# A change to a kernel

A Trainium2 kernel in raw Bass. Each change is traced through the code before it is run; then its result is given, and at the end why.

## The inputs

From the reference program:

~~~python
D_MODEL = 1024
BATCH = 1
SEQ = 512
DEPTH = 1
D_MIX = D_MODEL
ATT_HEADS = 8
ATT_HEAD_DIM = 64
ATT_WIDTH = ATT_HEADS * ATT_HEAD_DIM
DILATED_PATTERNS = ((128, 1), (512, 4), (2048, 16))
Q_BLOCK = 128
ROPE_THETA = 10000.0
GLA_HEADS = 4
GLA_KEY_DIM = 64
GLA_VAL_DIM = 128
GLA_KEY_WIDTH = GLA_HEADS * GLA_KEY_DIM
GLA_VAL_WIDTH = GLA_HEADS * GLA_VAL_DIM
GLA_GATE_RANK = 16
GLA_GATE_NORMALIZER = 16.0
GLA_CHUNK = 64
IN_SPLITS = (ATT_WIDTH, ATT_WIDTH, ATT_WIDTH, GLA_KEY_WIDTH, GLA_KEY_WIDTH,
             GLA_VAL_WIDTH, GLA_VAL_WIDTH, GLA_GATE_RANK)
D_IN = sum(IN_SPLITS)
N_EXPERTS = 32
TOP_K = 4
D_FF = D_MODEL
SWIGLU_LIMIT = 7.0
SWIGLU_ALPHA = 1.702
MOE_BLOCK = 128
NORM_EPS = 1e-6
N_MOD = 6
CHUNK = 64
D_MIX_2 = D_MODEL
D_POOL = D_MIX_2 // 2
POOL_WINDOWS = (2, 4, 8, 16)
N_POOL_GROUPS = len(POOL_WINDOWS)
POOL_GROUP = D_POOL // N_POOL_GROUPS
D_RWKV = D_MIX_2 - D_POOL
RWKV_HEAD = 64
N_RWKV_HEADS = D_RWKV // RWKV_HEAD
DECAY_LORA = 64
def setup_inputs(seed=0):
    out = dict(first_inputs(seed))
    for name, value in second_inputs(seed + 1).items():
        if name != "x":
            out[name + "_2"] = value
    return out
def setup_inputs(seed=0):
    import zlib
    import numpy as np
    out = dict(_drawn_inputs(seed))
    spreads = {}
    factors = {'b_gate_up': 6.79,
     'b_down': 8.0,
     'g_post_ffn': 3.218,
     'pool_scale_2': 3.828,
     'a0_2': 3.377,
     'k_k_2': 7.205,
     'k_a_2': 2.739,
     'gn_gain_2': 3.206,
     'gn_bias_2': 7.855}
    for name, (base, spread) in spreads.items():
        noise = np.random.default_rng([zlib.crc32(name.encode()), seed]).standard_normal(out[name].shape)
        drawn = base * np.exp(spread * noise) if base else spread * noise
        out[name] = __import__('jax').numpy.asarray(drawn.astype(out[name].dtype))
    for name, factor in factors.items():
        out[name] = (out[name] * factor).astype(out[name].dtype)
    return out
~~~

## The kernel

This version passes the check below. Parts that the changes do not touch are left out, as marked.

~~~python
from contextlib import ExitStack
import numpy as np
import concourse.bass as bass
from concourse import mybir
F32 = mybir.dt.float32
F32R = mybir.dt.float32r
I32 = mybir.dt.int32
U32 = mybir.dt.uint32
ALU = mybir.AluOpType
ACT = mybir.ActivationFunctionType
AX = mybir.AxisListType
P = 128
S = 512
NT = S // P
D = 1024
KT = D // P
# ... lines 17 to 24 left out
QUARTERS = 4
EXTRA = (S * TOPK) // (SLOTS + 1)
NBLK = NE + EXTRA
PLACES = -(-S // SLOTS)
# ... lines 29 to 38 left out
PART = CHUNK // QUARTERS
# ... lines 40 to 115 left out
        self.sem, self.n = sem, 0
# ... lines 117 to 126 left out
        self.sb = lambda n, s, dt=F32, at=None: (at or ctx).enter_context(nc.sbuf_tensor(n, s, dt))
        self.sem = lambda n: ctx.enter_context(nc.semaphore(n))
# ... lines 129 to 137 left out
        def sem(name):
            own.append(self.nc.alloc_semaphore(name))
            return own[-1]
# ... lines 141 to 146 left out
def persistent(k):
    k.x = k.sb("x", [P, NT, D])
# ... lines 149 to 166 left out
def stage_front(k, front):
    nc, d = k.nc, k.d
    k.gate2 = k.sb("gate2", [P, D], at=front)
    k.mod = k.sb("mod", [P, 4, D], at=front)
# ... lines 171 to 180 left out
    HEAD = D // WB
    ROWS = 4 * D // WB
# ... lines 183 to 187 left out
    with ExitStack() as ctx:
        sb = lambda n, s, dt=F32: k.sb(n, s, dt, at=ctx)
        sem = k.stage_semaphores(ctx)
# ... lines 191 to 195 left out
        gain = sb("gain", [P, D])
# ... lines 197 to 205 left out
        normed = lambda t: k.proj[:, t, D:2 * D]
        turned = lambda q: k.proj[:, q // 2, D_IN - D + q % 2 * S:D_IN - D + (q % 2 + 1) * S]
# ... lines 208 to 300 left out
        with nc.Block() as block:
# ... lines 302 to 331 left out
            def _(act):
                act.dma_start(k.sq[:], d["square"][:, 0:NSQ, :]).then_inc(sq_in, 16)
                act.wait_ge(mod_zero, 1)
                act.dma_start(flat(k.mod[0:1]), d["b_mod"][:, 2 * D:]).then_inc(bias_in, 16)
# ... lines 336 to 343 left out
                act.activation(rstd[:], sumsq[:], ACT.Sqrt, scale=1.0 / D,
# ... lines 345 to 418 left out
                for t in range(NT):
                    for half in range(2):
                        act.wait_ge(x_turned, 2 * t + half + 1)
                        out = k.proj[:, 2 * half:2 * half + 2, D_IN - D:].rearrange("p a (b s) -> p a b s", b=2)
# ... lines 423 to 607 left out
            def _(dve):
# ... lines 609 to 617 left out
                def products(n, a, first):
# ... lines 619 to 633 left out
                    dve.sem_inc(products_done, 1)
                def scale_products(half):
                    for part in range(2):
                        products(items.index(("scale", half, part)), acc[:, half, :], None)
                    dve.sem_inc(scale_ready, 1)
                def row_products(b):
# ... lines 640 to 646 left out
                    dve.sem_inc(row_ready, 1)
# ... lines 648 to 682 left out
                def rotate(t):
# ... lines 684 to 694 left out
                    dve.sem_inc(rope_done, 1)
# ... lines 696 to 738 left out
def mixers(k, front):
# ... lines 740 to 757 left out
    k.w_out = k.sb("w_out", [P, KT, D], at=front)
    k.w_out_in = k.sem("w_out_in")
    with ExitStack() as ctx:
        sb = lambda n, s, dt=F32: k.sb(n, s, dt, at=ctx)
        sem = k.stage_semaphores(ctx)
# ... lines 763 to 810 left out
        with nc.Block() as block:
            @block.sync
            def _(sp):
# ... lines 814 to 816 left out
                sp.dma_start(d["expert_rows"].rearrange("(b p) n -> p b n", p=SLOTS)[:, NE:, :],
                             zeros[0:SLOTS, :].unsqueeze(1).broadcast_to([SLOTS, EXTRA, D])).then_inc(zeros_out, 16)
# ... lines 819 to 1025 left out
def stage_router(k, front):
    nc, d = k.nc, k.d
    with ExitStack() as ctx:
        sb = lambda n, s, dt=F32: k.sb(n, s, dt, at=ctx)
        sem = k.stage_semaphores(ctx)
        turned = k.catT
        h2 = sb("h2", [P, NT, D])
        scaled = sb("scaled", [P, D])
        junk = sb("router_junk", [P, D])
# ... lines 1035 to 1051 left out
        units = sb("units", [P, NE, PLACES])
# ... lines 1053 to 1083 left out
        with nc.Block() as block:
# ... lines 1085 to 1196 left out
            def _(act):
                def root(part, t):
                    chain(act.activation(rstd[:, part, t:t + 1], sumsq[:, part, t:t + 1], ACT.Sqrt,
                                         scale=1.0 / D, bias=k.eps[:, 0:1]))
# ... lines 1201 to 1206 left out
                def y_norm(t):
# ... lines 1208 to 1211 left out
                    act.sem_inc(y_sumsq, 1)
                def x_norm(t):
# ... lines 1214 to 1217 left out
                    act.sem_inc(x_sumsq, 1)
# ... lines 1219 to 1236 left out
            def _(dve):
                chain = k.dve_chain.on(dve)
                over_c = lambda ap: ap.unsqueeze(1).broadcast_to([P, TOPK, NE])
                def residual(t):
# ... lines 1241 to 1244 left out
                    dve.sem_inc(y_read, 1)
# ... lines 1246 to 1269 left out
                    chain(dve.tensor_tensor(past[:, :, 1:], ranked[:, t, :].unsqueeze(2).broadcast_to(
                        [P, TOPK, PLACES - 1]), edges[:, 1:].unsqueeze(1).broadcast_to(
                        [P, TOPK, PLACES - 1]), ALU.is_ge))
                    chain(dve.tensor_reduce(k.place[:, t, :], past[:, :, 1:], AX.X, ALU.add))
                    dve.scalar_tensor_tensor(k.inside[:, t, :], k.place[:, t, :], -float(SLOTS), ranked[:, t, :],
                                             ALU.mult, ALU.add)
                    chain(dve.scalar_tensor_tensor(code[:, t, :], indexf[:, t, 0:TOPK], float(PLACES),
                                                   k.place[:, t, :], ALU.mult, ALU.add))
                    if t >= 2:
                        dve.wait_ge(slots_ps, t - 1)
                    for c in range(TOPK):
                        dve.tensor_scalar(at_slot[:, t % 2, c, :], insides, k.inside[:, t, c:c + 1], None,
                                          ALU.is_equal)
                        ins = dve.tensor_scalar(at_code[t % 2][:, c, :], codes, code[:, t, c:c + 1],
                                                token[:, t:t + 1], ALU.is_equal, ALU.mult)
                    ins.then_inc(onehots_ready, 1)
                dve.wait_ge(o_root, 1)
                chain(dve.reciprocal(k.o_sums[:], k.o_sums[:]))
                for t in range(NT):
                    o = k.cat[:, t, :].rearrange("p (h n) -> p h n", h=HG)
                    scale = k.o_sums[:, t * HG:(t + 1) * HG].unsqueeze(2).broadcast_to([P, HG, DV])
                    dve.tensor_tensor(o, o, scale, ALU.mult).then_inc(cat_ready, 1)
                dve.wait_ge(x_in, 16)
                residual(0)
                make_h2(0)
                residual(1)
                make_h2(1)
                residual(2)
                make_h2(2)
                dve.wait_ge(const_in, 64)
                choose(0)
                residual(3)
                choose(1)
                make_h2(3)
                find_slots(0)
                choose(2)
                find_slots(1)
                choose(3)
                find_slots(2)
                find_slots(3)
                dve.memset(ones[:], 1.0)
                dve.wait_ge(total_ps, 1)
                total = total_bank[:, 0:NE]
                chain(dve.tensor_tensor(units[:], total.unsqueeze(2).broadcast_to([P, NE, PLACES]),
                                        edges.unsqueeze(1).broadcast_to([P, NE, PLACES]), ALU.is_gt))
                chain(dve.tensor_reduce(cnt[:, 0, :], units[:], AX.X, ALU.add))
                chain(dve.tensor_scalar(cnt[:, 0, :], cnt[:, 0, :], 1.0, None, ALU.max))
                chain(dve.tensor_tensor_scan(cnt[:, 1, :], ones[:], cnt[:, 0, :], 0.0, ALU.mult, ALU.add))
                dve.tensor_tensor(k.base[:], cnt[:, 1, :], cnt[:, 0, :], ALU.subtract)
                chain(dve.tensor_tensor(cmp[:, 0, :], cnt[:, 1, :], token[:, 0:1].broadcast_to([P, NE]),
                                        ALU.is_le))
                dve.tensor_reduce(col[:, 0:1], cmp[:, 0, :], AX.X, ALU.add)
                chain(dve.tensor_tensor(cmp[:, 1, :], cmp[:, 0, :], cnt[:, 0, :], ALU.mult))
                chain(dve.tensor_reduce(col[:, 2:3], cmp[:, 1, :], AX.X, ALU.add))
                dve.tensor_scalar(col[:, 0:1], col[:, 0:1], float(NE - 1), None, ALU.min)
                chain(dve.tensor_tensor(col[:, 3:4], token[:, 0:1], col[:, 2:3], ALU.subtract))
                dve.tensor_scalar(unit_lane[:], insides, col[:, 0:1], None, ALU.is_equal)
                chain(dve.tensor_scalar(col[:, 3:4], col[:, 3:4], float(PLACES - 1), None, ALU.min))
                dve.scalar_tensor_tensor(col[:, 1:2], col[:, 0:1], float(PLACES), col[:, 3:4], ALU.mult, ALU.add
                                         ).then_inc(plan_ready, 1)
                dve.tensor_scalar(k.table[:, ENDS:ENDS + NE], cnt[0:1, 1, :], -1.0, None, ALU.add)
                dve.tensor_copy(k.table[:, TABLE - 1:TABLE], cnt[0:1, 1, NE - 1:NE])
                dve.tensor_scalar(k.table[:, TABLE - 2:TABLE - 1], cnt[0:1, 1, NE - 1:NE], -1.0, None, ALU.add)
                dve.wait_ge(slots_ps, NT)
                dve.tensor_scalar(k.slots[:], k.bank(2)[:, 0:CODES], float(QUARTERS), token[:, NT:NT + 1], ALU.mult,
                                  ALU.add)
                dve.wait_ge(plan_ps, 1)
                dve.tensor_copy(k.lane[:], k.bank(5)[:, 2 * P:3 * P])
                dve.tensor_copy(k.table[:, 0:2 * P], k.bank(5)[0:1, 0:2 * P])
BY_DVE = (0, 1, 3, 4, 6, 8, 9, 11)
BY_ACT = (2, 5, 7, 10)
BLOCKS = STAGED // 2
def stage_experts(k):
    nc, d = k.nc, k.d
    with ExitStack() as ctx:
        sb = lambda n, s, dt=F32: k.sb(n, s, dt, at=ctx)
        sem = k.stage_semaphores(ctx)
        staging = sb("staging", [P, STAGED * CHUNK])
        ring = sb("ring", [P, RING, CHUNK - PART])
        bias = sb("bias", [P, 2, PART], F32R)
# ... lines 1350 to 1356 stand in the diff
        glu = sb("glu", [P, GLU])
        hT = sb("hiddenT", [P, 2, P])
        y = sb("y_rows", [P, D // QUARTERS])
        gsum = sb("gsum", [P, LINE])
        raw_bias = ring[:, RING - 1, 0:PART]
        hidden = glu
        raw_in = k.raw_in
        bias_in = sem("bias_in")
        bias_set = sem("bias_set")
        bias_high = sem("bias_high")
        bias_ready = sem("bias_ready")
        quarter_in = sem("quarter_in")
        pick_ready = sem("pick_ready")
        pick_used = sem("pick_used")
        slot_ready = sem("slot_ready")
        slot_seen = sem("slot_seen")
        rows_in = sem("rows_in")
# ... lines 1374 to 1380 stand in the diff
        dve_filled = sem("dve_filled")
        act_filled = sem("act_filled")
        chunk_done = sem("chunk_done")
        lin_ready = sem("lin_ready")
        glu_ready = sem("glu_ready")
        hidden_ready = sem("hidden_ready")
        turned_ps = sem("hidden_turned_ps")
        hT_ready = sem("hiddenT_ready")
        y_read = sem("expert_y_read")
        y_seen = sem("expert_y_seen")
        y_out = sem("expert_y_out")
        settled = sem("early_settled")
        gate_diff = sem("gate_diff")
        gate_exp = sem("gate_exp")
        def units_on(eng):
            return eng.value_load(k.table[0:1, TABLE - 1:TABLE], min_val=NE, max_val=NBLK)
        def expert_on(eng, i):
            return eng.value_load(k.table[0:1, bass.ds(i, 1)], min_val=0, max_val=NE - 1)
        def after(eng, sem, n):
            if not isinstance(n, int) or n > 0:
                eng.wait_ge(sem, n)
        def staged(i, e, c, first, size):
            if isinstance(i, int) and i == 0 and c < EARLY:
                return k.early_slab(c)[:, first:first + size]
            at = (e * (CHUNKS // 2) + c // 2) % BLOCKS
            if isinstance(at, int):
                at = (2 * at + c % 2) * CHUNK + first
                return staging[:, at:at + size]
            return staging[:, bass.ds(at * (2 * CHUNK) + (c % 2 * CHUNK + first), size)]
        def own_slot(m):
            return staging[:, m * CHUNK:(m + 1) * CHUNK]
        def filled(eng, i, pos):
            if pos in BY_ACT:
                eng.wait_ge(act_filled, i * len(BY_ACT) + (BY_ACT.index(pos) + 1))
            else:
                eng.wait_ge(dve_filled, i * len(BY_DVE) + (BY_DVE.index(pos) + 1))
        def store_of(n):
            return d["expert_rows"][bass.ds(n, SLOTS), :].rearrange("r (c n) -> c r n", c=QUARTERS)
        with nc.Block() as block:
            @block.sync
            def _(sp):
                up = lambda e, q: d["w_gate_up"][(e * KT + q) * P:(e * KT + q + 1) * P, :]
                down = lambda e, m: d["w_down"][(e * 4 + m) * P:(e * 4 + m + 1) * P, :]
                def free(c, last):
                    if c < KT:
                        sp.wait_ge(chunk_done, last * CHUNKS + (c + 1))
                    else:
                        sp.wait_ge(chunk_done, last * CHUNKS + (CHUNKS + c + 1))
                def arrived(m):
                    sp.wait_ge(raw_in[m % STAGED], 16 * (m // STAGED + 1))
                    sp.sem_inc(chunk_in, 1)
                for c in range(QUARTERS):
                    sp.dma_start(raw_bias[c * NE:(c + 1) * NE, :], d["b_gate_up"][:, c * PART:(c + 1) * PART]
                                 ).then_inc(bias_in, 16)
                sp.dma_start(quarter[:], d["quarters"]).then_inc(quarter_in, 16)
                for m in range(EARLY - AHEAD):
                    arrived(m)
                for m in range(EARLY, NE * CHUNKS):
                    e, c = m // CHUNKS, m % CHUNKS
                    old = m - STAGED
                    if old >= 0:
                        if old % CHUNKS == 0 or old == 0:
                            of = old // CHUNKS
                            last = sp.value_load(k.table[0:1, ENDS + of:ENDS + of + 1], min_val=0, max_val=NBLK - 1)
                        free(old % CHUNKS, last)
                    sp.dma_start(staging[:, m % STAGED * CHUNK:(m % STAGED + 1) * CHUNK],
                                 up(e, c) if c < KT else down(e, c - KT)).then_inc(raw_in[m % STAGED], 16)
                    arrived(m - AHEAD)
                for m in range(NE * CHUNKS - AHEAD, NE * CHUNKS):
                    arrived(m)
            @block.gpsimd
            def _(pool):
                units = units_on(pool)
                by_quarter = d["h2"].rearrange("t (c n) -> (t c) n", c=QUARTERS)
                def gather(i, out, at, done):
                    code = pool.value_load(k.table[0:1, bass.ds(i + P, 1)], min_val=0, max_val=CODES - 1)
                    pool.tensor_copy(slot[:, at:at + 1], k.slots[:, bass.ds(code, 1)]).then_inc(slot_ready, 1)
                    pool.wait_ge(slot_ready, i + 1)
                    pool.sem_inc(slot_seen, 1)
# ... lines 1460 to 1484 stand in the diff
                ident = k.sq[:, IDENT, :]
                def turn_rows(i, src=rows):
                    pe.wait_ge(rows_here, i + 1)
                    after(pe, rowsT_ready, i)
                    for b in range(2):
                        mm = pe.transpose(k.bank(6)[:, b * P:(b + 1) * P], src[:, b * P:(b + 1) * P], ident)
                    mm.then_inc(rows_ps, 1)
                def add_bias(i):
                    pe.wait_ge(pick_ready, i + 1)
                    first = not (isinstance(i, int) and i == 0)
                    if first:
                        pe.wait_ge(lin_ready, i)
                        pe.wait_ge(glu_ready, i)
                    for part in range(2):
                        mm = pe.matmul(k.bank(0), pick[:], bias[:, part, :], start=first and part == 0,
                                       stop=not first and part == 1, skip_group_check=True)
                    mm.then_inc(pick_used, 1)
                def up(i, e, qs=range(KT)):
                    first = isinstance(i, int) and i == 0
                    for q in qs:
                        if q == 0:
                            pe.wait_ge(rowsT_ready, i + 1)
                        filled(pe, i, q)
                        row = slice(q // 2 * SLOTS, (q // 2 + 1) * SLOTS)
                        for c in range(QUARTERS):
                            w = ring[:, q % RING, (c - 1) * PART:c * PART] if c else staged(i, e, q, 0, PART)
                            mm = pe.matmul(k.bank(0)[c * SLOTS:(c + 1) * SLOTS, :], rowsT[:, q % 2, row], w,
                                           start=first and q == 0, stop=not first and q == KT - 1,
                                           skip_group_check=True)
                        mm.then_inc(chunk_done, 1)
                def turn_hidden(i):
                    pe.wait_ge(hidden_ready, i + 1)
                    after(pe, hT_ready, i)
                    for b in range(2):
                        mm = pe.transpose(k.bank(2)[:, b * P:(b + 1) * P], hidden[:, b * P:(b + 1) * P], ident)
                    mm.then_inc(turned_ps, 1)
                def down(n, i, e):
                    for m in range(4):
                        if m == 0:
                            pe.wait_ge(hT_ready, n + 1)
                            after(pe, y_read, n)
                        filled(pe, i, KT + m)
                        for b in range(2):
                            for c in range(QUARTERS):
                                w = (ring[:, (KT + m) % RING, (c - 1) * PART + b * GLU:(c - 1) * PART + (b + 1) * GLU] if c
                                     else staged(i, e, KT + m, b * GLU, GLU))
                                mm = pe.matmul(k.bank(4)[c * SLOTS:(c + 1) * SLOTS, 0:GLU],
                                               hT[:, b, m * SLOTS:(m + 1) * SLOTS], w,
                                               start=(m == 0 and b == 0), stop=(m == 3 and b == 1))
                        mm.then_inc(chunk_done, 1)
                turn_rows(0, y)
                up(0, 0, range(0, KT // 2))
                turn_rows(1)
                up(0, 0, range(KT // 2, KT))
                pe.wait_ge(bias_ready, 1)
                add_bias(0)
                pe.wait_ge(chunk_done, KT)
                pe.sem_inc(chunk_done, CHUNKS - KT)
                pe.wait_ge(settled, EARLY)
                turn_hidden(0)
                turn_rows(2)
                add_bias(1)
                with pe.Fori(1, units) as i:
                    up(i, expert_on(pe, i))
                    down(i - 1, i, expert_on(pe, i - 1))
                    turn_hidden(i)
                    turn_rows(i + 2)
                    add_bias(i + 1)
                end = pe.value_load(k.table[0:1, TABLE - 2:TABLE - 1], min_val=NE - 1, max_val=NBLK - 1)
                pe.wait_ge(chunk_done, units * CHUNKS)
                pe.sem_inc(chunk_done, KT)
                down(end, units, NE - 1)
            @block.scalar
            def _(act):
                units = units_on(act)
                def fill(i, e, pos):
                    act.wait_ge(chunk_in, e * CHUNKS + (pos + 1))
                    after(act, chunk_done, i * CHUNKS + (pos - RING + 1))
                    act.activation(ring[:, pos % RING, :], staged(i, e, pos, PART, CHUNK - PART), ACT.Copy
                                   ).then_inc(act_filled, 1)
# ... lines 1565 to 1573 left out
                def rows_turned(i, done):
                    act.wait_ge(rows_ps, i + 1)
# ... lines 1576 to 1582 left out
                def store_y(n):
                    act.wait_ge(y_read, n + 1)
                    act.sem_inc(y_seen, 1)
                    act.dma_start(store_of(n * SLOTS), y[:]).then_inc(y_out, 16)
                act.sem_inc(y_out, 16)
# ... lines 1588 to 1597 left out
                act.sem_inc(act_filled, 1)
# ... lines 1599 to 1603 left out
                with act.Fori(1, units) as i:
# ... lines 1605 to 1614 left out
                act.wait_ge(act_filled, units * len(BY_ACT) + 1)
                act.sem_inc(act_filled, 2)
                fill(units, NE - 1, 10)
# ... lines 1618 to 1620 left out
                read_y(end, units * CHUNKS + CHUNKS)
                store_y(end)
                act.wait_ge(y_out, 16 * units + 16)
                act.sem_inc(y_seen, 1)
            @block.vector
            def _(dve):
                chain = k.dve_chain.on(dve)
                units = units_on(dve)
# ... lines 1629 to 1667 left out
                dve.sem_inc(dve_filled, 3)
# ... lines 1669 to 1674 left out
                with dve.Fori(1, units) as i:
# ... lines 1676 to 1689 left out
                dve.wait_ge(dve_filled, units * len(BY_DVE) + 2)
                dve.sem_inc(dve_filled, 3)
                for pos in (8, 9, 11):
                    fill(units, NE - 1, pos)
# ... lines 1694 to 1701 left out
                dve.wait_ge(chunk_done, units * CHUNKS)
# ... lines 1703 to 1732 left out
def stage_second(k):
# ... lines 1734 to 1755 left out
    choices.append(at(K_F - 4, TOPK * D).rearrange("p (c n) -> p c n", c=TOPK))
    b_down = at(V_F, D)[0:3 * NE, :]
    gate_split = at(G_A, NT * 3 * NE).rearrange("p (t m e) -> p t m e", t=NT, m=3)
    diag = at(V_F + 3, 2 * NT * P).rearrange("p (m n) -> p m n", n=P)
    with ExitStack() as ctx:
        sb = lambda n, s, dt=F32: k.sb(n, s, dt, at=ctx)
        sem = k.stage_semaphores(ctx)
# ... lines 1763 to 1836 left out
        with nc.Block() as block:
# ... lines 1838 to 1862 left out
            def _(pe):
                def low_rank(i, j, rows):
                    pe.matmul(side_bank(i), w_lora[rows, j * P:(j + 1) * P], z2[rows, LR_F, 1:S + 1],
# ... lines 1866 to 1953 left out
            def _(act):
                chain = k.act_chain.on(act)
                def acc_norm(t):
# ... lines 1957 to 1959 left out
                    act.activation(acc_rstd[:, t:t + 1], acc_sumsq[:, t:t + 1], ACT.Sqrt, scale=1.0 / D,
                                   bias=k.eps[:, 0:1]).then_inc(acc_root, 1)
                def x_norm(t):
# ... lines 1963 to 1965 left out
                    act.activation(rstd[:, t:t + 1], sumsq[:, t:t + 1], ACT.Sqrt, scale=1.0 / D,
# ... lines 1967 to 2226 left out
def stage_rwkv(k):
# ... lines 2228 to 2231 left out
    with ExitStack() as ctx:
        sb = lambda n, s, dt=F32: k.sb(n, s, dt, at=ctx)
        sem = k.stage_semaphores(ctx)
# ... lines 2235 to 2240 left out
        w_first = sb("w_out_2_first", [P, 4, D])
# ... lines 2242 to 2260 left out
        gain = spare[:, 0:D]
        normed = spare[:, D:2 * D].rearrange("p (a n) -> p a n", a=2)
        final = product[:].rearrange("p (a t) h n -> p a (t h n)", a=2)
        yb = k.beta
        junk = k.alpha[:].rearrange("p c j n -> p (c j n)")[:, 0:D]
# ... lines 2266 to 2268 left out
        kappa_of = lambda rows, j, c: k.kappa[rows, j, chunk(c)]
        rho_of = lambda rows, j, c: k.rho[rows, j, chunk(c)]
        beta_of = lambda rows, j, c: k.beta[rows, j, chunk(c)]
        alpha_of = lambda rows, j, c: k.alpha[rows, c, j, :]
# ... lines 2273 to 2332 left out
        with nc.Block() as block:
# ... lines 2334 to 2346 left out
            def _(pe):
# ... lines 2348 to 2376 left out
                def gather(t):
                    for m in range(4):
                        for half in range(2):
                            for side in range(2):
                                mm = pe.matmul(k.bank(2 * t + half)[halves[side], (4 + m) * CH:(5 + m) * CH],
                                               solveT[halves[half], t, m, side, :],
                                               p[halves[half], t, side, m, :], start=True, stop=True)
                    mm.then_inc(x_ps, 1)
                def by_chunk(out, left, right, t):
                    for h in range(HR):
                        for rows in halves:
                            mm = pe.matmul(out[rows, h * CH:(h + 1) * CH], left[rows, t, h, :], right(rows, t, h),
# ... lines 2389 to 2396 left out
                for t in range(NT):
# ... lines 2398 to 2415 left out
                    spread(2, product[:, 2 * (t % 2)],
                           lambda rows, m, half: heads(k.v_tok[:, t, :])[rows, head(m, half), :])
                    alpha_by_half(t)
                    pe.wait_ge(dve_read, 4 * t + 3)
                    by_chunk(k.bank(6), product[:, 2 * (t % 2) + 1:2 * (t % 2) + 2],
                             lambda rows, _, h: k.v_tok[rows, t, h * CH:(h + 1) * CH], 0).then_inc(prod_ps, 1)
# ... lines 2422 to 2428 left out
                for s in range(NL):
                    for t in range(NT):
# ... lines 2431 to 2433 left out
                        spread(t, level[:, t], lambda rows, m, half: solve[rows, t, m, half, :]).then_inc(p_ps, 1)
                    for t in range(NT):
                        pe.wait_ge(p_ready, NT * s + t + 1)
                        if s < NL - 1:
                            gather(t)
                        else:
                            for m in range(4):
                                for side in range(2):
                                    at = (2 * m + side) * CH
                                    for rows in halves:
                                        mm = pe.matmul(k.bank(2 * t)[rows, at:at + CH], p[rows, t, side, m, :],
                                                       solveT[rows, t, m, side, :], start=True, stop=True)
# ... lines 2446 to 2460 left out
                for t in range(NT):
                    pe.wait_ge(solved_low, t + 1)
                    pe.wait_ge(solved_high, t + 1)
                    for h in range(HR):
                        for rows in halves:
                            mm = pe.matmul(pairs(k.pp[t][rows, h * P:(h + 1) * P]), out_sa[rows, t, h, :],
                                           solved[rows, t, :, h, :], start=True, stop=True)
# ... lines 2468 to 2482 left out
                def outer(c, left, right, start, stop):
                    rows = halves[c % 2]
                    for h in range(HR):
                        mm = pe.matmul(k.bank(4 + c % 2)[halves[h % 2], h // 2 * CH:(h // 2 + 1) * CH],
                                       left[rows, c // 2, h * CH:(h + 1) * CH], right(rows, h),
# ... lines 2488 to 2490 left out
                def with_v(c):
                    outer(c, kappa_tok, lambda rows, h: k.v_tok[rows, c // 2, h * CH:(h + 1) * CH], True, False)
                def first_half(g, units):
                    t, n = g // 2, g % 2
                    for q in units:
# ... lines 2496 to 2503 left out
                for c in range(NCH):
# ... lines 2505 to 2521 left out
                    outer(c, beta_tok, lambda rows, h: sa[rows, h * CH:(h + 1) * CH], False, True
# ... lines 2523 to 2549 left out
            def _(act):
# ... lines 2551 to 2596 left out
                for t in range(NT):
                    act.wait_ge(sum_ready, t + 1)
                    chain(act.activation(junk, k.x[:, t, :], ACT.Square, accum_out=sumsq[:, t:t + 1]))
                    act.activation(rstd[:, t:t + 1], sumsq[:, t:t + 1], ACT.Sqrt, scale=1.0 / D,
                                   bias=k.eps[:, 0:1]).then_inc(final_root, 1)
            @block.vector
            def _(dve):
# ... lines 2604 to 2686 left out
                for c in range(NCH):
                    t, rows = c // 2, halves[c % 2]
                    dve.wait_ge(sa_ps, c + 1)
                    dve.tensor_tensor(by_parity(heads(sa[rows, :])), two_banks(0)[rows],
                                      by_parity(solved[rows, t, 0]), ALU.add).then_inc(sa_ready, 1)
# ... lines 2692 to 2697 left out
                    y = by_parity(heads(y_v[rows, t, :]))
                    dve.tensor_tensor(y, y, two_banks(1)[rows], ALU.add).then_inc(y_read, 1)
# ... lines 2700 to 2723 left out
def build(nc, dram):
    with ExitStack() as ctx:
# ... lines 2726 to 2736 left out
        k.gate2 = k.sb("gate2_back", [P, D])
# ... lines 2738 to 2743 left out
def packed_first_columns(a):
    parts = [a["c"], np.asarray(a["b_mod"]).reshape(-1)[0:2 * D], a["g_pre_mix"]]
    return np.ascontiguousarray(np.concatenate([np.asarray(v).reshape(-1, P) for v in parts]).T)
def kernel(**inputs):
# ... lines 2748 to 2750 left out
    arrays = {
# ... lines 2752 to 2754 left out
        "w_gate_up": a["w_gate_up"][0].reshape(NE, KT, P, QUARTERS, GLU, 2).transpose(
            0, 1, 2, 3, 5, 4).reshape(NE * KT * P, CHUNK),
        "w_down": a["w_down"][0].reshape(NE, 4, 2, P, QUARTERS, GLU).transpose(0, 1, 3, 4, 2, 5).reshape(
            NE * 4 * P, CHUNK),
        "b_gate_up": a["b_gate_up"][0].reshape(NE, QUARTERS, GLU, 2).transpose(0, 1, 3, 2).reshape(NE, QUARTERS * PART),
# ... lines 2760 to 2781 left out
    dram["out"] = nc.dram_tensor("out", [S, D], F32, kind="ExternalOutput").ap()
    dram["h2"] = nc.dram_tensor("h2_rows", [S, D], F32, kind="Internal").ap()
    dram["expert_rows"] = nc.dram_tensor("expert_rows", [NBLK * SLOTS, D], F32, kind="Internal").ap()
    dram["gate2"] = nc.dram_tensor("gate2_row", [1, D], F32, kind="Internal").ap()
    build(nc, dram)
    result = run_bass_kernel_spmd(nc, [sent], core_ids=[0])
    return result.results[0]["out"].reshape(1, S, D)
~~~

## The check

Each version is built for the chip and then run in the instruction-level simulator with its race detector on. The run must end, and the outputs must be finite and agree with the reference within bounds. A version can fail by a data race, a semaphore race, a deadlock, NaN or inf, wrong values, a read of memory that it has not written, or a refusal by the build. The simulator fills memory that was never written with NaN and refuses most reads of bytes that still belong to an earlier tile.

## Change 1, to the kernel above

~~~diff
--- before.py
+++ after.py
@@ -1350,7 +1350,6 @@
         quarter = sb("quarter", [P, P])
         pick = sb("pick", [P, P], F32R)
         slot = sb("slot", [P, LINE], I32)
-        landing = sb("rows_landing", [P, D // QUARTERS])
         rows = sb("rows", [P, D // QUARTERS])
         rowsT = sb("rowsT", [P, 2, P])
         lin = sb("lin", [P, GLU])
@@ -1374,7 +1373,6 @@
         first_in = [sem(f"first_rows{m}_in") for m in range(2)]
         rows_here = sem("rows_here")
         rows_free = sem("rows_free")
-        rows_moved = sem("rows_moved")
         rows_ps = sem("rows_ps")
         rowsT_ready = sem("rowsT_ready")
         chunk_in = sem("chunk_in")
@@ -1460,25 +1458,22 @@
                     pool.indirect_dma_start(
                         out=out[:], out_offset=None, in_=by_quarter,
                         in_offset=bass.IndirectOffsetOnAxis(ap=slot[:, at:at + 1], axis=0)).then_inc(done, 16)
-                def move_rows(i):
-                    pool.wait_ge(rows_in, 16 * i - 16)
-                    pool.wait_ge(rows_ps, i)
-                    pool.sem_inc(rows_free, 1)
-                    pool.tensor_copy(rows[:], landing[:]).then_inc(rows_here, 1)
-                    pool.wait_ge(rows_here, i + 1)
-                    pool.sem_inc(rows_moved, 1)
                 gather(0, y, 1, first_in[0])
                 gather(1, rows, 2, first_in[1])
-                gather(2, landing, 0, rows_in)
-                for m in range(2):
-                    pool.wait_ge(first_in[m], 16)
+                pool.wait_ge(first_in[0], 16)
+                pool.sem_inc(rows_here, 1)
+                pool.wait_ge(first_in[1], 16)
+                pool.sem_inc(rows_here, 1)
+                pool.wait_ge(rows_ps, 2)
+                pool.sem_inc(rows_free, 1)
+                gather(2, rows, 0, rows_in)
+                with pool.Fori(1, units) as i:
+                    pool.wait_ge(rows_in, 16 * i)
                     pool.sem_inc(rows_here, 1)
-                move_rows(2)
-                gather(3, landing, 0, rows_in)
-                with pool.Fori(1, units) as i:
-                    move_rows(i + 2)
-                    gather(i + 3, landing, 0, rows_in)
-                pool.wait_ge(rows_in, 16 * units + 16)
+                    pool.wait_ge(rows_ps, i + 2)
+                    pool.sem_inc(rows_free, 1)
+                    gather(i + 2, rows, 0, rows_in)
+                pool.wait_ge(rows_in, 16 * units)
             @block.tensor
             def _(pe):
                 units = units_on(pe)
~~~

### Trace

1. The diff, in order.
   - Hunk 1 deletes the SBUF buffer `landing` `[P, D // QUARTERS]`, that is 256 fp32 or 1 KiB per partition. `rows` stays.
   - Hunk 2 deletes the semaphore `rows_moved`.
   - Hunk 3 deletes `move_rows`, with its waits on `rows_in`, `rows_ps` and `rows_here`, its `tensor_copy` from `landing` to `rows`, and its incs of `rows_free`, `rows_here` and `rows_moved`.
   - Hunk 3 also unrolls the two `first_in` waits, adds a wait `rows_ps` 2 and an inc of `rows_free`, and sends gather 2 straight into `rows`. It then rewrites the Pool loop with index `i + 2` and changes the last wait to `16 * units`.

2. Removed names. `landing` was used only in the deleted lines of `stage_experts`. `rows_moved` is incremented only inside `move_rows`, and no printed line waits on it. Space shrinks by 1 KiB per partition, so no limit is approached.

3. Operands. `indirect_dma_start` with `out=rows[:]` has the same shape and memory as `gather(1, rows, 2, ...)` in the original. It is a legal SBUF destination on the GpSimd queue. `rows[:]` is also read by `pe.transpose(..., src[:, b * P:(b + 1) * P], ident)` in `turn_rows`, as before.

4. Can gather 2 overwrite `rows` while row block 1 is still being transposed? `turn_rows(0, y)` raises `rows_ps` to 1, and `turn_rows(1)`, which reads `rows`, raises it to 2. The increment sits on the second transpose (`mm.then_inc(rows_ps, 1)`), and the Trainium skill states that an engine-attached update fires on completion and that matmuls complete in program order. Pool has `pool.wait_ge(rows_ps, 2)` before gather 2, so the overwrite is ordered after the read. It is also ordered after gather 1 landed, by `pool.wait_ge(first_in[1], 16)`.

5. The same question in the loop. In trip i=1 Pool waits `rows_in` 16 (gather 2 landed), sets `rows_here` to 3, waits `rows_ps` 3 (`turn_rows(2)` done), then issues gather 3 into `rows`. In trip i=10 it waits 160, sets `rows_here` to 12, waits `rows_ps` 12 (`turn_rows(11)` done) and issues gather 12. Each write of `rows` follows the read of the previous block. Each read follows the landing, because `rows_here` rises only after the full multiple of 16. The single buffer is guarded for these trips.

6. Can `rows_in` be met by two DMAs at once? Only one gather on `rows_in` is in flight, since each trip waits `16 * i` before issuing the next. The partial counts of two gathers cannot mix.

7. `slot[:, 0:1]` is rewritten by `tensor_copy` in each gather. The prior gather that reads it has reached its full count by the `rows_in` wait at the top of the trip. `slot_ready` counts one per gather: gathers 0, 1, 2 give 3, and gather 3 waits `slot_ready` 4. Index i in `gather(i + 2)` keeps that sequence contiguous, so `pool.wait_ge(slot_ready, i + 1)` is met every time.

8. The totals on `rows_in`. Does `Fori(1, units)` run to `units - 1`? The original issued gather 2, gather 3 and one per trip, and finished with `16 * units + 16`. That is `units + 1` gathers, hence `units - 1` trips. On PE, the loop ends with `down(units - 2, ...)`, and `down(end, ...)` follows with `end` from `TABLE - 2`, which holds units - 1. The bound is exclusive. The new code issues gather 2 plus `units - 1` more, so `units` gathers, and the last wait `16 * units` agrees.

9. The totals on `rows_here`. In the original: 2 from the `first_in` loop, 1 from `move_rows(2)`, and `units - 1` from the loop, in all `units + 2`. `move_rows(i)` itself waits `rows_here` at `i + 1`, which matches a Pool-only count. In the new code: 2 before the loop, plus one per trip for `units - 1` trips, in all `units + 1`. After the loop stands only `pool.wait_ge(rows_in, 16 * units)`, with no increment.

10. Does PE need the missing one? `turn_rows(i)` waits `pe.wait_ge(rows_here, i + 1)`. Before the loop PE runs blocks 0, 1 and 2, which need 1, 2 and 3. In loop trip i it runs `turn_rows(i + 2)`, which needs `i + 3`.
    - Trip 1 needs 4, which Pool trip 2 supplies.
    - Trip 10 needs 13, which Pool trip 11 supplies.
    - The last trip, i = `units - 1`, needs `units + 2`. Pool trip `units` would supply it, and that trip does not exist.

11. With the smallest legal value, `units` = 32 (`min_val=NE`). Pool's last trip is i=31: it waits `rows_in` 496, sets `rows_here` to 33, waits `rows_ps` 33 and issues gather 33. PE reaches `turn_rows(32)` in its trip 30, needing 33, so that wait passes and `rows_ps` becomes 33, which releases Pool. In trip 31 PE calls `turn_rows(33)` and waits `rows_here` 34. Pool then waits `rows_in` 512, which gather 33 meets, and ends its block with `rows_here` at 33. PE waits for ever.

12. Could another engine supply it? No printed line other than Pool's increments `rows_here`, and ACT's `rows_turned` waits on `rows_ps`. Some ACT and DVE lines are left out. The exact balance of step 9 in the passing code (`units + 2` supplied, `units + 2` needed) leaves nothing extra.

13. What follows on PE: `add_bias(units)`, the tail wait on `chunk_done` and `down(end, units, NE - 1)` are never issued. The last unit's product then never forms, and ACT's `read_y(end, ...)` and `store_y(end)` wait on it too. The kernel cannot end.

14. Weighing. The reuse of `rows` is ordered in both directions by `rows_ps` and `rows_in`, so no race is found in the printed lines. The shortfall of one in `rows_here` does not depend on timing or on the value of `units`. It is met on every schedule at PE's last loop trip. The forecast is a hang.

Verdict before the run: it deadlocks (chance of passing: 4 in 100).

### Result

The version deadlocked.

~~~text
DeadlockException: Deadlock detected!
simulate(): machine quiescent with 9 timeline(s) still parked — deadlock:
  The program has branches, so an instruction said to be still to come may never run.
  Core 0: PE is stuck at I-6804 (RegisterAlu, just before kernel.py:1485): rows_here (Sem134) is 81 and must be >= 82. Everything found on this core that adds to it has run; PL I-6419 (EventSemaphore) is the last in program order.
  Core 0: SP is stuck at I-7534 (EventSemaphore): barrier_Pool_Activation_PE_DVE_SP_release (Sem97) is 0 and must be >= 1. PL I-7537 (EventSemaphore, just before kernel.py:136) would add 4, but comes 1 instruction after I-7536, where PL is stuck; 5 more instructions would add to it.
  Core 0: ACT is stuck at I-7136 (Activation, kernel.py:1558): chunk_done (Sem141) is 960 and must be >= 967. PE I-6573 (Matmult, kernel.py:1506) adds 1 on each pass of its loop, and PE is stuck in that loop at I-6804; 16 more instructions would add to it.
  Core 0: PL is stuck at I-7536 (EventSemaphore, just before kernel.py:136): barrier_Pool_Activation_PE_DVE_SP_gather (Sem96) is 1 and must be >= 4. ACT I-7527 (Drain) would add 1, but comes 16 instructions after I-7136, where ACT is stuck; 22 more instructions woul
~~~

## Trying a fix

Steps 9 to 11 found it. Here `units` is 80: in trip 79 PE's `turn_rows(81)` needs `rows_here` 82, and Pool stops at 81. The last landing needs its own increment after the final `rows_in` wait. ACT's `chunk_done` 960 follows; the message is cut.

~~~diff
--- before.py
+++ after.py
@@ -1475,4 +1475,5 @@
                     gather(i + 2, rows, 0, rows_in)
                 pool.wait_ge(rows_in, 16 * units)
+                pool.sem_inc(rows_here, 1)
             @block.tensor
             def _(pe):
~~~

The added increment brings `rows_here` to `units + 2`, here 82, after gather `units + 1` has landed in full. It is ordered after PE's previous wait through `rows_ps`, so no semaphore race appears. No space is used. `rows_free` totals `units`, as in the passing kernel. The remaining risk is a second fault in PE's tail or in left-out lines, which the run had not reached. Chance of passing: 93 in 100.

The patched version passed the check.

The pass confirms that one increment after the last `rows_in` wait lets the run end with right values, and the check found no second fault in PE's tail or in the left-out lines; the patched version was not run on a chip. The patch cures the fault: it announces a gather that has landed in full. It gives up nothing of the change, and `landing`, `move_rows` and `rows_moved` stay removed.

## Why change 1 failed

The deciding rule is the code's own count: each block that PE turns needs its own increment of `rows_here`, given after that block's gather has landed. In the passing kernel `move_rows(2)` before the loop supplied the third increment, so trip i announced block i + 2. The new loop announces block i + 1 in trip i, which leaves block `units + 1` for after the loop. A chip would hang too: the Trainium skill's page on debugging hangs names unsatisfiable semaphore waits as a cause.

The trace in hindsight. Steps 9 to 11 decided it, and the run bears out their count. The first sentence of step 7 is too wide: gathers 0 and 1 write columns 1 and 2 of `slot`, and column 0 is written only from gather 2 on. Step 12 rested partly on left-out ACT and DVE lines; the message settles it with "Everything found on this core that adds to it has run". The absence of a race in steps 4 to 7 is supported by the patched version's pass in the simulator, which keeps those lines. The trace named no second fault, and none showed.

To carry over. When a change shifts which trip of a loop signals which block, total the semaphore's increments before, inside and after the loop and compare with the consumer's last wait.
